# A change to a kernel

A Trainium2 kernel in Tile. Each change is traced through the code before it is run; then its result is given, and at the end why.

## The inputs

From the reference program:

~~~python
D_MODEL = 1024
BATCH = 1
SEQ = 1024
DEPTH = 1
EPS = 1e-6
A_WIDTH = 768
A_GROUPS = 4
A_GROUP_DIM = A_WIDTH // A_GROUPS
CHUNK = 128
B_PATTERNS = ((128, 1), (512, 4), (2048, 16))
B_GROUPS = len(B_PATTERNS)
B_HEADS_PER_GROUP = 4
B_HEADS = B_GROUPS * B_HEADS_PER_GROUP
B_HEAD_DIM = 64
B_QKV_WIDTH = B_HEADS * B_HEAD_DIM
B_OUT_WIDTH = B_HEADS_PER_GROUP * B_HEAD_DIM
BLOCK = 128
MEM_LEN = 256
M_HEADS = 4
M_HEAD_DIM = 128
M_WIDTH = M_HEADS * M_HEAD_DIM
N_BRANCHES = 3
REL_BUCKETS = 32
REL_MAX_DISTANCE = 2048
IN_SIZES = (A_WIDTH, A_WIDTH, A_WIDTH,
            B_QKV_WIDTH, B_QKV_WIDTH, B_QKV_WIDTH, B_OUT_WIDTH,
            M_WIDTH, M_WIDTH,
            N_BRANCHES * D_MODEL)
IN_TOTAL = sum(IN_SIZES)
kernel_name = "hybrid_sgu_dilated_memory_block"
_first_inputs = setup_inputs
_narrow_inputs = setup_inputs
~~~

The reference program's inputs, by name, type and shape:

~~~text
x: float32 [1, 1024, 1024]
mem: float32 [1, 256, 1024]
norm_w: float32 [1024]
w_in: float32 [1024, 8960]
gate_b: float32 [3, 1024]
a_v_norm_w: float32 [768]
a_v_norm_b: float32 [768]
a_spatial_w: float32 [4, 128, 128]
a_spatial_b: float32 [4, 128]
b_q_norm_w: float32 [64]
b_k_norm_w: float32 [64]
rel_bias: float32 [32, 12]
mem_norm_w: float32 [1024]
m_w_kv: float32 [1024, 1024]
m_q_norm_w: float32 [128]
m_k_norm_w: float32 [128]
proj_a: float32 [768, 1024]
proj_b: float32 [256, 1024]
proj_m: float32 [512, 1024]
w_out: float32 [1024, 1024]
~~~

## The kernel

This version passes the check below. Parts that the changes do not touch are left out, as marked.

~~~python
import math
from collections import deque
from contextlib import ExitStack
import numpy as np
import concourse.bass as bass
import concourse.tile as tile
from concourse import mybir
from concourse.masks import make_identity
from concourse._compat import with_exitstack
F32 = mybir.dt.float32
F32R = mybir.dt.float32r
I32 = mybir.dt.int32
AF = mybir.ActivationFunctionType
ALU = mybir.AluOpType
AX = mybir.AxisListType
PSUM = bass.MemoryType.PSUM
DRAM = bass.MemoryType.DRAM
P = 128
D = 1024
S = 1024
KT = D // P
EPS = 1e-6
NEG = -1e30
DIL = (1, 4, 16)
MEM = 256
AW = 768
PW = 384
WW = 512
PAIRS = 21
# ... lines 30 to 52 left out
):
    nc = tc.nc
    V, A, G, T = nc.vector, nc.scalar, nc.gpsimd, nc.tensor
    const = ctx.enter_context(tc.tile_pool(name="const", bufs=1))
    small = ctx.enter_context(tc.tile_pool(name="small", bufs=3))
    wpool = ctx.enter_context(tc.tile_pool(name="wpool", bufs=1))
    ps = ctx.enter_context(tc.tile_pool(name="ps", bufs=2, space=PSUM))
    dram = ctx.enter_context(tc.tile_pool(name="dram", bufs=1, space=DRAM))
    hstack = ExitStack()
    hpool = hstack.enter_context(tc.tile_pool(name="hpool", bufs=1))
    ident = const.tile([P, P], F32, name="ident")
    make_identity(nc, ident)
    ones = const.tile([P, P], F32, name="ones")
    V.memset(ones, 1.0)
    eps_c = const.tile([P, 1], F32, name="eps_c")
    V.memset(eps_c, EPS)
    warm = const.tile([P, 1], F32, name="warm")
    A.activation(out=warm, in_=eps_c, func=AF.Sqrt)
    colt = const.tile([P, 32], F32, name="colt")
# ... lines 72 to 74 left out
    wq8 = const.tile([P, 1], F32, name="wq8")
    gb = const.tile([P, 24], F32, name="gb")
    def load_consts():
        nc.sync.dma_start(out=colt, in_=cols)
        V.tensor_single_scalar(out=wq8, in_=colt[:, 16:17], scalar=0.125, op=ALU.mult)
        nc.sync.dma_start(out=gb, in_=gate_b)
        V.tensor_single_scalar(out=gb, in_=gb, scalar=0.5, op=ALU.mult)
    hh = hpool.tile([P, KT, S], F32R, name="hh")
    hl = hpool.tile([P, KT, S], F32R, name="hl")
    pages = []
    def page(shape, name, dtype=F32, tag="pg", **kw):
        return pages[-1].tile(shape, dtype, name=name, tag=tag, **kw)
    def rsqrt(a, n, scale):
        V.tensor_scalar(out=a, in0=a, scalar1=scale, scalar2=EPS, op0=ALU.mult, op1=ALU.add)
        y = small.tile([P, 32], F32, name="rs_y", tag="rs_y")[:, :n]
        t = small.tile([P, 32], F32, name="rs_t", tag="rs_t")[:, :n]
        V.tensor_single_scalar(out=y.bitcast(I32), in_=a.bitcast(I32), scalar=1, op=ALU.logical_shift_right)
        V.tensor_scalar(out=y.bitcast(I32), in0=y.bitcast(I32), scalar1=-1.0,
                        scalar2=float(0x5F3759DF), op0=ALU.mult, op1=ALU.add)
        for it in range(3):
            V.tensor_tensor(out=t, in0=y, in1=y, op=ALU.mult)
            V.tensor_tensor(out=t, in0=t, in1=a, op=ALU.mult)
            V.tensor_scalar(out=t, in0=t, scalar1=-0.5, scalar2=1.5, op0=ALU.mult, op1=ALU.add)
            V.tensor_tensor(out=a if it == 2 else y, in0=y, in1=t, op=ALU.mult)
    def split(hi, lo, y):
        A.copy(out=hi, in_=y)
        V.tensor_tensor(out=lo, in0=y, in1=hi.bitcast(F32), op=ALU.subtract)
    def raw(src, n, name):
        st = wpool.tile([P, WW], F32, name=f"ws_{name}", tag="ws", bufs=4)[:, :n]
        nc.sync.dma_start(out=st, in_=src)
        return st
    def parts(st, n, name):
        hi = wpool.tile([P, WW], F32R, name=f"wh_{name}", tag="wh", bufs=9)[:, :n]
        lo = wpool.tile([P, WW], F32R, name=f"wl_{name}", tag="wl", bufs=9)[:, :n]
        split(hi, lo, st)
        return hi, lo
    def piece(src, n, name):
        return parts(raw(src, n, name), n, name)
    def block(src, n, name):
        return [piece(src[:, k * n:(k + 1) * n], n, f"{name}_{k}") for k in range(KT)]
    def mm3(o, ah, al, bh, bl, first, last):
        T.matmul(o, lhsT=ah, rhs=bh, start=first, stop=False)
        T.matmul(o, lhsT=ah, rhs=bl, start=False, stop=False)
        T.matmul(o, lhsT=al, rhs=bh, start=False, stop=last)
    def load_cols(src, cw, name):
        n = cw // P
        kp = KT // n
        xs = []
        for i in range(n):
            xp = page([P, kp, cw], f"xs_{name}{i}")
            nc.sync.dma_start(out=xp, in_=src[:, i * kp * cw:(i + 1) * kp * cw].rearrange("p (k t) -> p k t", t=cw))
            xs.append(xp)
        return xs
    def squares(xs, cw, name, eng, levels=1):
        n = cw // P
        kp = KT // n
# ... lines 131 to 137 left out
        eng.tensor_tensor(out=s, in0=s, in1=sqs[1], op=ALU.add)
# ... lines 139 to 142 left out
    def sum_squares(sm, cw, name):
        s, m = sm
        pt = ps.tile([P, 512], F32, name=f"np_{name}", tag="tr")[:, :cw]
        for k in range(m):
            T.matmul(pt, lhsT=ones, rhs=s[:, k, :], start=k == 0, stop=k == m - 1)
        return pt
# ... lines 149 to 151 left out
        A.activation(out=rs, in_=pt, func=AF.Sqrt, scale=1.0 / D, bias=eps_c)
        V.reciprocal(out=rs, in_=rs)
# ... lines 154 to 163 left out
    def tok(ap3, k, g, j):
        d = DIL[g]
        if d == 1:
            return ap3[:, k, j * P:(j + 1) * P]
        if d == 4:
            r, b = divmod(j, 2)
            return ap3[:, k, 512 * b:512 * (b + 1)].rearrange("p (i r) -> p r i", r=4)[:, r, :]
        return ap3[:, k, :].rearrange("p (i r) -> p r i", r=8)[:, j, :]
    class Unit:
        pass
    scr_q = dram.tile([S, 512], F32, name="scr_q")
    mss = [const.tile([P, 16], F32, name=f"mss{hp}") for hp in range(2)]
    cstack = ExitStack()
    cpool = cstack.enter_context(tc.tile_pool(name="cpool", bufs=1, side="right"))
    th_ = [cpool.tile([P, 4, 512], F32R, name=f"th{w}") for w in range(4)]
    tl_ = [cpool.tile([P, 4, 512], F32R, name=f"tl{w}") for w in range(4)]
    with tc.tile_pool(name="spool", bufs=6, side="right") as spool:
# ... lines 181 to 183 left out
        def load_x(i):
            o = sum(widths[:i]) * KT
            xcs.append(load_cols(xT[:, o:o + widths[i] * KT], widths[i], f"x{i}"))
        sq_ = {}
        def square_x(i):
            sq_[i] = squares(xcs[i], widths[i], f"x{i}", G if i else V, 1 if i else 2)
        sm_ = {}
        def sum_x(i):
            sm_[i] = sum_squares(sq_[i], widths[i], f"x{i}")
        def norm_x(i):
            def dst(k0):
                if i < 2:
                    return tuple(h[:, k0:k0 + 4, 512 * i:512 * i + P] for h in (hh, hl))
                return tuple(h[:, k0:k0 + 4, :].rearrange("p k (b t) -> p k b t", b=2)[:, :, :, (i - 1) * P:i * P]
                             for h in (hh, hl))
            normalize(xcs[i], sm_[i], nw, dst, widths[i], f"x{i}", tag="rs", bufs=2)
# ... lines 200 to 212 left out
        def proj_mq(j, between=None):
            pt = ps.tile([P, 512], F32, name=f"pq_{j}", tag="pj", bufs=4)
            for k in range(KT):
                if k == 5 and between is not None:
                    sum_x(between)
                mm3(pt, tok(hh, k, 0, j), tok(hl, k, 0, j), wq_[k][0], wq_[k][1], k == 0, k == KT - 1)
            n = page([P, 512], f"qnat{j}", tag="qn", bufs=2)
            jk = page([P, P], f"qjk{j}", tag="jk", bufs=2)
            A.copy(out=n, in_=pt)
            for hd in range(4):
                A.activation(out=jk, in_=pt[:, hd * P:(hd + 1) * P], func=AF.Square,
                             accum_out=mss[hd // 2][:, 2 * j + hd % 2:2 * j + hd % 2 + 1])
            A.dma_start(out=scr_q[j * P:(j + 1) * P, :], in_=n)
# ... lines 226 to 259 left out
        proj_mq(7)
        pages.pop()
    scr_us = [dram.tile([P, S], F32, name=f"scr_us{i}") for i in range(6)]
    scr_zm = [dram.tile([P, S], F32, name=f"scr_zm{i}") for i in range(4)]
    scr_zb = [dram.tile([P, S], F32, name=f"scr_zb{i}") for i in range(2)]
    scr_g = [[dram.tile([P, S], F32, name=f"scr_g{br}{dt}") for dt in range(KT)] for br in range(3)]
    pairs = ([("u", i) for i in range(6)] + [("m", i) for i in range(2)] + [("b", 0)]
             + [("g", br, dt) for br in (1, 2, 0) for dt in range(0, KT, 2)])
    h11 = (hh[:, 0:4, 0:512], hl[:, 0:4, 0:512])
    h21 = (hh[:, 4:8, 0:512], hl[:, 4:8, 0:512])
    h22 = (hh[:, 4:8, 512:S], hl[:, 4:8, 512:S])
    rights = [h11, h21, (th_[1], tl_[1]), (th_[2], tl_[2]), (th_[0], tl_[0]), (th_[3], tl_[3]), h22]
    with tc.tile_pool(name="tpool", bufs=1, side="right") as tp:
        prepared = deque()
        steps = deque()
        def prep(i):
            w = {}
            def load(q):
                src = w_t[i][:, q * 512:(q + 1) * 512]
                if i % 2 == 0:
                    return raw(src, 512, f"t{i}{q}")
                st = tp.tile([P, 512], F32, name=f"wr_{i}{q}", tag="wr", bufs=4)
                nc.sync.dma_start(out=st, in_=src)
                return st
            def loads():
                w[11], w[12], w[21], w[22] = load(0), load(3), load(1), load(2)
            def out(st, q):
                prepared.append(parts(st, 512, f"t{i}_{q}"))
            def s1():
                w["s"] = tp.tile([P, 512], F32, name=f"s1_{i}", tag="s1")
                V.tensor_tensor(out=w["s"], in0=w[21], in1=w[22], op=ALU.add)
                V.tensor_tensor(out=w[21], in0=w[11], in1=w[21], op=ALU.subtract)
                V.tensor_tensor(out=w[11], in0=w["s"], in1=w[11], op=ALU.subtract)
                out(w[11], 1)
            def s6():
                V.tensor_tensor(out=w[12], in0=w[12], in1=w[11], op=ALU.subtract)
                out(w[12], 6)
            def first():
                out(w[11], 0)
            steps.extend([loads, first, lambda: out(w[12], 2), s1, lambda: out(w[21], 3), lambda: out(w["s"], 4),
                          lambda: out(w[22], 5), s6])
        def silu2(z, o, name):
            th = tp.tile([P, 512], F32, name=f"th_{name}", tag="th")
            A.activation(out=th, in_=z, func=AF.Tanh, scale=0.5)
            V.scalar_tensor_tensor(out=o, in0=th, scalar=1.0, in1=z, op0=ALU.add, op1=ALU.mult)
        def finish(kind, o, q, name):
            d = o[q // 2][:, 512 * (q % 2):512 * (q % 2) + 512]
            if kind[0] == "g":
                col = kind[1] * KT + kind[2] + q // 2
                A.activation(out=d, in_=d, func=AF.Tanh, scale=0.5, bias=gb[:, col:col + 1])
            elif kind[0] == "u" and q < 2:
                A.activation(out=d, in_=d, func=AF.Gelu)
            else:
                silu2(d, d, name)
            if kind[0] == "u" and q in (1, 2):
# ... lines 315 to 319 left out
        LOOK = 5
        for _ in range(LOOK + 1):
            steps.popleft()()
        for i, kind in enumerate(pairs):
            o = [tp.tile([P, S], F32, name=f"o{i}{c}", tag="o", bufs=3) for c in range(2)]
            sa, sab, sc_ = (tp.tile([P, 512], F32, name=f"s{c}{i}", tag=f"s{c}") for c in ("a", "ab", "c"))
            quarter = lambda q: o[q // 2][:, 512 * (q % 2):512 * (q % 2) + 512]
            def add(q, psum, s):
                V.tensor_tensor(out=quarter(q), in0=psum, in1=s, op=ALU.add)
                finish(kind, o, q, f"{i}{q}")
            for q in range(7):
# ... lines 331 to 335 left out
                acc = ps.tile([P, 512], F32, name=f"t{i}_{q}", tag="pj", bufs=4)
# ... lines 337 to 362 left out
    ypool = rstack.enter_context(tc.tile_pool(name="ypool", bufs=10, side="right"))
    pages.append(ypool)
    tab = const.tile([33, 12], F32, name="tab")
    scr_b = [dram.tile([4, P * PW], F32, name=f"scr_b{g}") for g in range(3)]
    ohs = []
    def bias_load():
        V.memset(tab[32:33, :], NEG)
        nc.sync.dma_start(out=tab[0:32, :], in_=rel)
        for g in range(3):
            ohs.append(page([33, PW], f"oh{g}"))
            nc.sync.dma_start(out=ohs[g], in_=onehot[:, g, :])
    def bias_rows(g):
        pb = ps.tile([P, 512], F32, name=f"pb{g}", tag="tr")
        T.matmul(pb[0:4, :PW], lhsT=tab[:, 4 * g:4 * g + 4], rhs=ohs[g], start=True, stop=True)
        br = page([4, PW], f"br{g}")
        V.tensor_copy(out=br, in_=pb[0:4, :PW])
        A.dma_start(out=scr_b[g].rearrange("h (q c) -> h q c", c=PW),
                    in_=br.unsqueeze(1).to_broadcast([4, P, PW]))
    att = ExitStack()
    ap_ = att.enter_context(tc.tile_pool(name="att", bufs=2, side="right"))
    oscr = [[dram.tile([S, 132], F32, name=f"oscr{g}{hp}") for hp in range(2)] for g in range(3)]
    queue = deque()
    pace = [0.0, 0.0]
    def spread(slots):
        pace[0], pace[1] = len(queue) / slots, 0.0
    def drain():
        while queue:
            queue.popleft()()
    def pump():
        pace[1] += pace[0]
        while pace[1] > 0.999 and queue:
            queue.popleft()()
            pace[1] -= 1.0
    def schedule(tiles, lags):
        stages = [f() for f in tiles]
        return [[stages[t - lags[q]][q] for q in range(len(lags) - 1, -1, -1) if 0 <= t - lags[q] < len(tiles)]
                for t in range(len(tiles) + lags[-1])]
    def stream(tiles, lags, start=(), wait=0):
        queue.extend(start)
        queue.extend([lambda: None] * wait)
        for step in schedule(tiles, lags):
            queue.extend(step)
    def proj_b(g, hp):
# ... lines 406 to 408 left out
        u.ss = small.tile([P, 32], F32, name=f"ss{g}{hp}", tag="ss")
        w = block(w_b[2 * g + hp], PW, f"b{g}{hp}")
        spread(64)
        for j in range(8):
            pt = ps.tile([P, 512], F32, name=f"pb_{g}{hp}{j}", tag="pj", bufs=4)
# ... lines 414 to 416 left out
            n = ap_.tile([P, 256], F32, name=f"nat_{g}{hp}{j}", tag="nat", bufs=11)
# ... lines 418 to 420 left out
            sq = ap_.tile([P, 256], F32, name=f"sq_{g}{hp}{j}", tag="sq")
# ... lines 422 to 431 left out
    def att_b_begin(u):
        g, hp = u.g, u.hp
        rsqrt(u.ss, 32, 1.0 / 64)
        u.bias = ap_.tile([P, 2, 256], F32, name=f"bias{g}{hp}", tag="bias")
        v = scr_b[g][2 * hp:2 * hp + 2, 127:127 + P * 383].rearrange("h (q c) -> q h c", c=383)
        c0 = 0 if g < 2 else 128
        G.dma_start(out=u.bias[:, :, c0:256], in_=v[:, :, c0:256])
    def att_b(u, j):
        g, hp = u.g, u.hp
        nm = f"{g}{hp}{j}"
        split = g < 2
        kc = (j % 4) * P
        prev = (g == 0 and j > 0) or (g == 1 and j % 2 == 1)
        nk = 2 if prev else 1
        W = nk * P
        c = Unit()
        def pn():
            n3 = u.nat[j].rearrange("p (a b) -> p a b", b=64)
            G.tensor_tensor(out=n3, in0=n3, in1=u.ss[:, 4 * j:4 * j + 4].unsqueeze(2).to_broadcast([P, 4, 64]),
                            op=ALU.mult)
        def s0():
            pt = ps.tile([P, 512], F32, name=f"qkt_{nm}", tag="tr")
            T.transpose(pt[:, 0:128], u.nat[j][:, 0:128], ident)
            T.transpose(pt[:, 128:256], u.nat[j][:, 128:256], ident)
            if j % 4 == 0:
                u.prev = getattr(u, "cur", None)
                u.cur = (ap_.tile([P, 512], F32R, name=f"kh_{nm}", tag="kh"),
                         ap_.tile([P, 512], F32R, name=f"kl_{nm}", tag="kl") if split else None)
            c.prev, (c.kh, c.kl) = u.prev, u.cur
            c.qh = qh = ap_.tile([P, 256], F32R, name=f"qh_{nm}", tag="qh", bufs=3)[:, :P]
            kh = c.kh[:, kc:kc + P]
            if split:
                c.ql = ap_.tile([P, 256], F32R, name=f"ql_{nm}", tag="ql", bufs=3)[:, :P]
# ... lines 465 to 473 left out
        def s1():
            c.pr = pr = ap_.tile([P, 2, 256], F32, name=f"pr_{nm}", tag="pr", bufs=4)
            c.ob = ob = ap_.tile([P, 132], F32, name=f"ob_{nm}", tag="ob", bufs=5)
            ng = small.tile([P, 2], F32, name=f"ng_{nm}", tag="ng")
            scs = []
            for e in range(2):
                r = slice(64 * e, 64 * e + 64)
                sc = ps.tile([P, 512], F32, name=f"sc_{nm}{e}", tag="sc")[:, :W]
                if not split:
                    T.matmul(sc, lhsT=c.qh[r].bitcast(F32), rhs=c.kh[r, kc:kc + P].bitcast(F32),
                             start=True, stop=True)
                elif prev and j % 4 == 0:
                    ph, pl = c.prev
                    mm3(sc[:, 0:128], c.qh[r], c.ql[r], ph[r, 384:512], pl[r, 384:512], True, True)
                    mm3(sc[:, 128:256], c.qh[r], c.ql[r], c.kh[r, 0:128], c.kl[r, 0:128], True, True)
                else:
                    ks = slice(kc - (nk - 1) * P, kc + P)
                    mm3(sc, c.qh[r], c.ql[r], c.kh[r, ks], c.kl[r, ks], True, True)
                scs.append(sc)
            for e in range(2):
                V.tensor_tensor_reduce(out=pr[:, e, :W], in0=scs[e], in1=u.bias[:, e, 256 - W:256], op0=ALU.add,
                                       op1=ALU.max, scale=1.0, scalar=-3e38, accum_out=ob[:, 128 + e:129 + e])
            V.tensor_single_scalar(out=ng, in_=ob[:, 128:130], scalar=-1.0, op=ALU.mult)
            for e in range(2):
                A.activation(out=pr[:, e, :W], in_=pr[:, e, :W], func=AF.Exp, bias=ng[:, e:e + 1],
                             accum_out=ob[:, 130 + e:131 + e])
        def s2():
            p2 = ps.tile([P, 512], F32, name=f"pt_{nm}", tag="tr")
            c.ph = ap_.tile([P, 512], F32R, name=f"pTh_{nm}", tag="pTh")
            c.pl = ap_.tile([P, 512], F32R, name=f"pTl_{nm}", tag="pTl")
            for b in range(nk):
                for e in range(2):
                    i = 2 * b + e
                    T.transpose(p2[:, i * P:(i + 1) * P], c.pr[:, e, b * P:(b + 1) * P], ident)
            A.copy(out=c.ph[:, :2 * W], in_=p2[:, :2 * W])
            V.tensor_tensor(out=c.pl[:, :2 * W], in0=p2[:, :2 * W], in1=c.ph[:, :2 * W].bitcast(F32),
                            op=ALU.subtract)
        def s3():
            po = ps.tile([P, 512], F32, name=f"po_{nm}", tag="tr")
# ... lines 513 to 526 left out
    def combine(yb, j):
        c = Unit()
        def load():
            c.cb = cb = page([P, 3, 2, 132], f"cb{j}")
            for hp in range(2):
                nc.sync.dma_start(out=cb[:, 0, hp, :], in_=oscr[0][hp][j * P:(j + 1) * P, :])
                v1 = oscr[1][hp].rearrange("(r i) c -> i r c", r=4)
                v2 = oscr[2][hp].rearrange("(r i) c -> i r c", r=8)
                nc.sync.dma_start(out=cb[:, 1, hp, :], in_=v1[32 * j:32 * j + 32])
                nc.sync.dma_start(out=cb[:, 2, hp, :], in_=v2[16 * j:16 * j + 16])
        def weights():
            cb = c.cb
            mx = small.tile([P, 4], F32, name=f"mx{j}", tag="mx")
            c.ew = ew = small.tile([P, 3, 2, 2], F32, name=f"ew{j}", tag="ew")
            dn = small.tile([P, 3, 2, 2], F32, name=f"dn{j}", tag="dn")
# ... lines 542 to 552 left out
        def sums():
            cb = c.cb
            for g in range(3):
                o4 = cb[:, g, :, 0:128].rearrange("p h (e d) -> p h e d", e=2)
                (V if g else G).tensor_tensor(out=o4, in0=o4, in1=c.ew[:, g].unsqueeze(3).to_broadcast([P, 2, 2, 64]),
                                              op=ALU.mult)
            ys = cb[:, 0, :, 0:128]
            V.tensor_tensor(out=ys, in0=ys, in1=cb[:, 1, :, 0:128], op=ALU.add)
            V.tensor_tensor(out=ys, in0=ys, in1=cb[:, 2, :, 0:128], op=ALU.add)
        def turn():
            pt = ps.tile([P, 512], F32, name=f"yt{j}", tag="tr")
            for hp in range(2):
                T.transpose(pt[:, hp * P:(hp + 1) * P], c.cb[:, 0, hp, 0:128], ident)
            for hp in range(2):
                A.copy(out=yb[hp][:, j * P:(j + 1) * P], in_=pt[:, hp * P:(hp + 1) * P])
        return load, weights, sums, turn
    MSC = 1.0 / math.sqrt(128.0)
    def kv_m(mh, ml):
        us = []
        ss = small.tile([P, 32], F32, name="kss", tag="ss")
        nat = []
        def project(w, b, name):
            pt = ps.tile([P, 512], F32, name=f"{name}{b}", tag="pj", bufs=4)
            for k in range(KT):
                c = slice(b * P, (b + 1) * P)
                mm3(pt, mh[k // 4][:, k % 4, c], ml[k // 4][:, k % 4, c], w[k][0], w[k][1], k == 0, k == KT - 1)
                pump()
            return pt
        w = block(w_kv[0], 512, "kvk")
        for b in range(2):
            pt = project(w, b, "pk")
            for hp in range(2):
                n = ap_.tile([P, 256], F32, name=f"knat_{hp}{b}", tag="nat", bufs=11)
                sq = ap_.tile([P, 256], F32, name=f"ksq_{hp}{b}", tag="sq")
# ... lines 587 to 599 left out
        for b in range(2):
            pt = project(w, b, "pv")
            v = ap_.tile([P, 512], F32, name=f"mv_{b}", tag="mv")
# ... lines 603 to 605 left out
        for hp in range(2):
# ... lines 607 to 610 left out
            u.kh = ap_.tile([P, 2, 256], F32R, name=f"mkh{hp}", tag="kh")
            u.kl = ap_.tile([P, 2, 256], F32R, name=f"mkl{hp}", tag="kl")
            for b in range(2):
                pt = ps.tile([P, 512], F32, name=f"kt_{hp}{b}", tag="tr")[:, :256]
# ... lines 615 to 623 left out
    def att_m(u, j):
# ... lines 625 to 627 left out
        def pl():
            c.nat = ap_.tile([P, 256], F32, name=f"mnat_{hp}{j}", tag="nat", bufs=11)
            nc.sync.dma_start(out=c.nat, in_=scr_q[j * P:(j + 1) * P, 256 * hp:256 * hp + 256])
        def pn():
            n3 = c.nat.rearrange("p (a b) -> p a b", b=128)
            G.tensor_tensor(out=n3, in0=n3, in1=u.ss[:, 2 * j:2 * j + 2].unsqueeze(2).to_broadcast([P, 2, 128]),
                            op=ALU.mult)
        def s0():
            pt = ps.tile([P, 512], F32, name=f"qt_{nm}", tag="tr")[:, :256]
            for e in range(2):
                T.transpose(pt[:, e * P:(e + 1) * P], c.nat[:, e * P:(e + 1) * P], ident)
            c.qh = ap_.tile([P, 256], F32R, name=f"qh_{nm}", tag="qh", bufs=3)
            c.ql = ap_.tile([P, 256], F32R, name=f"ql_{nm}", tag="ql", bufs=3)
            A.activation(out=c.qh, in_=pt, func=AF.Copy, scale=wmq)
            V.scalar_tensor_tensor(out=c.ql, in0=pt, scalar=wmq, in1=c.qh.bitcast(F32),
                                   op0=ALU.mult, op1=ALU.subtract)
        def s1():
            c.pr = pr = ap_.tile([P, 2, 256], F32, name=f"pr_{nm}", tag="pr", bufs=4)
            st = small.tile([P, 4], F32, name=f"st_{nm}", tag="st")
            for e in range(2):
                sc = ps.tile([P, 512], F32, name=f"sc_{nm}{e}", tag="sc")[:, :256]
                r = slice(e * P, (e + 1) * P)
                mm3(sc, c.qh[:, r], c.ql[:, r], u.kh[:, e, :], u.kl[:, e, :], True, True)
                V.tensor_reduce(out=st[:, e:e + 1], in_=sc, op=ALU.max, axis=AX.X)
                V.tensor_single_scalar(out=st[:, e:e + 1], in_=st[:, e:e + 1], scalar=-MSC, op=ALU.mult)
                A.activation(out=pr[:, e, :], in_=sc, func=AF.Exp, bias=st[:, e:e + 1], scale=MSC,
                             accum_out=st[:, 2 + e:3 + e])
            V.reciprocal(out=st[:, 2:4], in_=st[:, 2:4])
            G.tensor_tensor(out=pr, in0=pr, in1=st[:, 2:4].unsqueeze(2).to_broadcast([P, 2, 256]), op=ALU.mult)
        def s2():
            p2 = ps.tile([P, 512], F32, name=f"pt_{nm}", tag="tr")
            c.pT = ap_.tile([P, 512], F32, name=f"pT_{nm}", tag="pTh" if j % 2 else "pTl")
            for b in range(2):
                for e in range(2):
                    i = 2 * b + e
                    T.transpose(p2[:, i * P:(i + 1) * P], c.pr[:, e, b * P:(b + 1) * P], ident)
            (A.copy if j % 2 else V.tensor_copy)(out=c.pT, in_=p2)
        def s3():
            po = ps.tile([P, 512], F32, name=f"po_{nm}", tag="tr")[:, :256]
            for e in range(2):
                for b in range(2):
                    i = 2 * b + e
                    T.matmul(po[:, e * P:(e + 1) * P], lhsT=u.v[b][:, e * P:(e + 1) * P],
                             rhs=c.pT[:, i * P:(i + 1) * P], start=b == 0, stop=b == 1)
            for e in range(2):
                V.tensor_copy(out=u.y[e][:, j * P:(j + 1) * P], in_=po[:, e * P:(e + 1) * P])
# ... lines 674 to 691 left out
    scr_v = dram.tile([S, AW], F32, name="scr_v")
    def load_page(src, name):
        t = page([P, S], name)
        nc.sync.dma_start(out=t, in_=src)
        return t
    def z_mul(y, z):
        for i in range(2):
            t = slice(512 * i, 512 * i + 512)
            V.scalar_tensor_tensor(out=y[:, t], in0=z[:, t], scalar=0.5, in1=y[:, t], op0=ALU.mult, op1=ALU.mult)
# ... lines 701 to 703 left out
    def start_m(u):
        u.y = [page([P, S], f"ym{u.hp}{e}") for e in range(2)]
    def load_z(key, src):
        zs[key] = [load_page(t, f"z{key}{e}") for e, t in enumerate(src)]
    cs = schedule([(lambda j=j: combine(yb, j)) for j in range(8)], (0, 2, 3, 5))
# ... lines 709 to 717 left out
    queue.extend(lambda hp=hp: rsqrt(mss[hp], 16, 1.0 / 128) for hp in range(2))
# ... lines 719 to 722 left out
    LATE = 13
    spread(8 * LATE)
    ybs, yms = [], []
    def split_pages(y, name):
        h, l = page([P, S], f"{name}h", F32R), page([P, S], f"{name}l", F32R)
        split(h, l, y)
        return h, l
    VV = []
    def load_v(i):
        VV.append(page([P, KT, P], f"VV{i}"))
        nc.sync.dma_start(out=VV[i], in_=scr_v[:, i * P:(i + 1) * P].rearrange("(j p) c -> p j c", p=P))
    n = 0
    for hb in range(2):
        w = block(w_av[hb], PW, f"av{hb}")
        for j in range(8):
            if n == LATE:
                drain()
                att.close()
                t2 = rstack.enter_context(tc.tile_pool(name="t2", bufs=13, side="right"))
                pages.append(t2)
                for i in range(3):
                    load_v(i)
                early = [load_page(scr_g[1][dt], f"tg1{dt}") for dt in range(2)]
                ybs = [split_pages(yb[e], f"yb{e}") for e in range(2)]
            n += 1
            pt = ps.tile([P, 512], F32, name=f"pa{hb}{j}", tag="pj", bufs=4)[:, :PW]
            for k in range(KT):
                mm3(pt, tok(hh, k, 0, j), tok(hl, k, 0, j), w[k][0], w[k][1], k == 0, k == KT - 1)
                pump()
            vst = ap_.tile([P, 512], F32, name=f"vst{hb}{j}", tag="bias")[:, :PW] if n <= LATE else \
                page([P, PW], f"vst{hb}{j}")
            A.copy(out=vst, in_=pt)
            A.dma_start(out=scr_v[j * P:(j + 1) * P, hb * PW:(hb + 1) * PW], in_=vst)
    hstack.close()
    t1 = ctx.enter_context(tc.tile_pool(name="t1", bufs=1))
    def p1(shape, name, tag, bufs):
        return t1.tile(shape, F32, name=name, tag=tag, bufs=bufs)
    merged = [p1([P, S], f"merged{dt}", "mg", 8) for dt in range(KT)]
    mhl = [None] * KT
    def gates(br, wp, nk, ys):
        ahead = deque()
        def prepare(dt):
            if br == 1 and early:
                tg = early.pop(0)
            else:
                tg = p1([P, S], f"tg{br}{dt}", "tg", 3)
                nc.sync.dma_start(out=tg, in_=scr_g[br][dt])
            wk_ = []
            for k0 in range(0, nk, 4):
                n = min(4, nk - k0)
                ph, pl = piece(wp[dt][:, k0 * P:(k0 + n) * P], n * P, f"p{br}{dt}{k0}")
                wk_ += [(ph[:, c * P:(c + 1) * P], pl[:, c * P:(c + 1) * P]) for c in range(n)]
            ahead.append((tg, wk_))
        prepare(0)
        for dt in range(KT):
            if dt + 1 < KT:
                prepare(dt + 1)
            tg, wk_ = ahead.popleft()
            for i in range(2):
                t = slice(512 * i, 512 * i + 512)
                pp = ps.tile([P, 512], F32, name=f"pp{br}{dt}{i}", tag="pj", bufs=4)
                for k in range(nk):
                    mm3(pp, wk_[k][0], wk_[k][1], ys[k][0][:, t], ys[k][1][:, t], k == 0, k == nk - 1)
                    pump()
                m = merged[dt][:, t]
                if br == 1:
                    V.scalar_tensor_tensor(out=m, in0=tg[:, t], scalar=1.0, in1=pp, op0=ALU.add, op1=ALU.mult)
                else:
                    V.scalar_tensor_tensor(out=tg[:, t], in0=tg[:, t], scalar=1.0, in1=pp, op0=ALU.add, op1=ALU.mult)
                    (G if br else V).tensor_tensor(out=m, in0=m, in1=tg[:, t], op=ALU.add)
            if br == 0:
                mhl[dt] = hi, lo = mpage(f"mh{dt}"), mpage(f"ml{dt}")
                A.activation(out=hi, in_=merged[dt], func=AF.Copy, scale=0.5)
                V.scalar_tensor_tensor(out=lo, in0=merged[dt], scalar=0.5, in1=hi.bitcast(F32),
                                       op0=ALU.mult, op1=ALU.subtract)
    def a_parts(i):
        if i % 3 == 1:
            return [(0, 64, i // 3 * 2), (64, P, i // 3 * 2 + 1)]
        return [(0, P, i * P // 192)]
    spw = p1([P, 4, P], "spw", "spw", 1)
    nc.sync.dma_start(out=spw, in_=sp_w)
    bsb = p1([P, 4 * P], "bsb", "xr", 3)
    nc.sync.dma_start(out=bsb, in_=sp_b.rearrange("g t -> (g t)").partition_broadcast(P))
    off = p1([P, 6, P], "off", "off", 1)
    for g in range(4):
        G.affine_select(out=spw[:, g, :], in_=spw[:, g, :], pattern=[[1, P]], compare_op=ALU.is_ge,
                        fill=0.0, base=0, channel_multiplier=-1)
    mv = small.tile([P, KT, 2], F32, name="mv")
    bst = p1([P, KT, 6, 6], "bst", "bst", 1)
    rs = small.tile([P, 32], F32, name="lrs", tag="ss")
    yas = []
    def offsets():
        prs = ps.tile([P, 512], F32, name="prs", tag="tr")
        T.matmul(prs, lhsT=ones, rhs=spw.rearrange("p g t -> p (g t)"), start=True, stop=True)
        for i in range(6):
            for a, b, g in a_parts(i):
                V.scalar_tensor_tensor(out=off[a:b, i, :], in0=prs[a:b, g * P:(g + 1) * P], scalar=lnb[a:b, i:i + 1],
                                       in1=bsb[a:b, g * P:(g + 1) * P], op0=ALU.mult, op1=ALU.add)
    def gelu(i, h):
        h = range(4 * h, 4 * h + 4)
        A.activation(out=VV[i][:, h[0]:h[0] + 4, :], in_=VV[i][:, h[0]:h[0] + 4, :], func=AF.Gelu)
        for j in h:
            V.bn_stats(out=bst[:, j, i, :], in_=VV[i][:, j, :])
    def stats():
        for j in range(8):
            V.bn_aggr(out=mv[:, j, :], in_=bst[:, j, :, :])
        V.tensor_copy(out=rs[:, :8], in_=mv[:, :, 1])
        rsqrt(rs[:, :8], 8, 1.0)
        V.scalar_tensor_tensor(out=rs[:, 8:16], in0=mv[:, :, 0], scalar=-1.0, in1=rs[:, :8], op0=ALU.mult, op1=ALU.mult)
    def vhat(i):
        for j in range(8):
            A.activation(out=VV[i][:, j, :], in_=VV[i][:, j, :], func=AF.Identity, scale=rs[:, j:j + 1],
                         bias=rs[:, 8 + j:9 + j])
    def spatial(i):
        c = Unit()
        def load():
            c.us = p1([P, S], f"us{i}", "us", 2)
            nc.sync.dma_start(out=c.us, in_=scr_us[i])
            vhat(i)
        def half(h):
# ... lines 843 to 845 left out
            pm = ps.tile([P, 512], F32, name=f"mx{i}{h}", tag="sc")
# ... lines 847 to 859 left out
    def ym_split(i):
        y = mu[i // 2].y[i % 2]
        yms.append(split_m(y, f"ym{i}"))
    def split_m(y, name):
        h, l = (ypool.tile([P, S], F32R, name=f"{name}{c}", tag="pg") for c in "hl")
        split(h, l, y)
        return h, l
    for i in range(4):
        queue.append(lambda i=i: ym_split(i))
    for i in range(6):
        if i < 3:
            queue.append(lambda i=i: load_v(i + 3))
        queue.extend([lambda i=i, h=h: gelu(i, h) for h in range(2)])
    queue.extend([offsets, stats])
    stream([(lambda i=i: spatial(i)) for i in range(6)], (0, 1, 2))
    spread(92)
    gates(1, w_pb, 2, ybs)
    gates(2, w_pm, 4, yms)
    drain()
    mcount = [0]
    def mpage(name):
        mcount[0] += 1
        return (ypool if mcount[0] <= 10 else t2).tile([P, S], F32R, name=name, tag="pg")
    gates(0, w_pa, 6, yas)
    off = 0
    for bi, n in enumerate((384, 384, 256)):
        w = block(w_o[:, off * KT:(off + n) * KT], n, f"o{bi}")
        for j in range(8):
            xr = p1([P, 512], f"xr{bi}{j}", "xr", 3)[:, :n]
            nc.sync.dma_start(out=xr, in_=x[j * P:(j + 1) * P, off:off + n])
            pt = ps.tile([P, 512], F32, name=f"pout{bi}{j}", tag="pj", bufs=4)[:, :n]
            for k in range(KT):
                mm3(pt, mhl[k][0][:, j * P:(j + 1) * P], mhl[k][1][:, j * P:(j + 1) * P], w[k][0], w[k][1],
                    k == 0, k == KT - 1)
            V.tensor_tensor(out=xr, in0=pt, in1=xr, op=ALU.add)
            nc.sync.dma_start(out=out[j * P:(j + 1) * P, off:off + n], in_=xr)
        off += n
    rstack.close()
def _onehot():
    c = np.arange(PW)
    step = 255 - c
    oh = np.zeros((33, 3, PW), np.float32)
    for g, d in enumerate(DIL):
        ok = (step >= 0) & (step <= 128)
        if d == 16:
            ok &= step % 2 == 0
        dist = np.maximum(step, 0) * (d if d < 16 else 8)
        df = np.maximum(dist, 1).astype(np.float32)
        large = 16 + (np.log(df / np.float32(16)) / np.float32(math.log(2048 / 16)) * np.float32(16)).astype(np.int32)
        bucket = np.where(dist < 16, dist, np.minimum(large, 31))
        oh[np.where(ok, bucket, 32), g, c] = 1.0
    return oh
def _tiles(w):
    n = w.shape[1]
    return np.ascontiguousarray(w.reshape(-1, P, n).transpose(1, 0, 2).reshape(P, -1))
def kernel(**inputs):
# ... lines 916 to 922 left out
        w, np.cumsum([768, 768, 768, 768, 768, 768, 256, 512, 512]).tolist(), axis=1)
    pair = lambda a, u: a[:, u * 128:(u + 1) * 128]
    w_b = np.stack([_tiles(np.concatenate([pair(bq, u), pair(bk, u), pair(bv, u)], 1)) for u in range(6)])
    kv = i["m_w_kv"]
    w_kv = np.stack([_tiles(kv[:, :512]), _tiles(kv[:, 512:])])
    w_av = np.stack([_tiles(av[:, :384]), _tiles(av[:, 384:])])
    ct = lambda a: [a[:, c:c + 128] for c in range(0, a.shape[1], 128)]
    g3 = [gt[:, c * 1024:(c + 1) * 1024] for c in range(3)]
    seq = [t for uz in zip(ct(au), ct(az)) for t in uz] + ct(mz) + ct(bz) + ct(g3[1]) + ct(g3[2]) + ct(g3[0])
    quad = lambda a: a.reshape(4, P, P).transpose(1, 0, 2).reshape(P, 512)
    w_t = np.stack([np.concatenate([quad(seq[c][:512]), quad(seq[c + 1][:512]), quad(seq[c + 1][512:]),
                                    quad(seq[c][512:])], 1) for c in range(0, len(seq), 2)])
    pj = lambda a: np.stack([_tiles(t) for t in ct(a)])
    wo = i["w_out"]
    w_o = np.concatenate([_tiles(wo[:, 0:384]), _tiles(wo[:, 384:768]), _tiles(wo[:, 768:1024])], 1)
    col = lambda a: a.reshape(-1, P).T
    twice = lambda a: np.concatenate([a, a])[:, None]
    cols = np.concatenate([col(i["norm_w"]), col(i["mem_norm_w"]), twice(i["b_q_norm_w"]), twice(i["b_k_norm_w"]),
                           i["m_q_norm_w"][:, None], i["m_k_norm_w"][:, None],
                           col(i["a_v_norm_w"]), col(i["a_v_norm_b"])], 1)
    xt, mt = i["x"][0].T, i["mem"][0].T
    arrays = {
        "xT": np.concatenate([_tiles(t) for t in [xt[:, 0:128], xt[:, 512:640]] + [
            np.concatenate([xt[:, a:a + 128], xt[:, a + 512:a + 640]], 1) for a in (128, 256, 384)]], 1),
        "x": i["x"][0], "memT": np.concatenate([_tiles(mt[:, :128]), _tiles(mt[:, 128:])], 1),
        "w_b": w_b, "w_mq": _tiles(mq), "w_kv": w_kv, "w_av": w_av, "w_t": w_t,
        "w_pm": pj(i["proj_m"]), "w_pb": pj(i["proj_b"]), "w_pa": pj(i["proj_a"]), "w_o": w_o,
        "cols": cols, "gate_b": col(i["gate_b"].reshape(-1)),
        "sp_w": i["a_spatial_w"].transpose(2, 0, 1), "sp_b": i["a_spatial_b"],
# ... lines 952 to 955 left out
    for name, a in arrays.items():
        a = np.ascontiguousarray(a)
        feeds[f"in_{name}"] = a
        args.append(nc.dram_tensor(f"in_{name}", a.shape, _mybir.dt.from_np(a.dtype), kind="ExternalInput").ap())
    args.append(nc.dram_tensor("out_0", (S, D), _mybir.dt.float32, kind="ExternalOutput").ap())
# ... lines 961 to 965 left out
~~~

## The check

Each version is built for the chip and then run in the instruction-level simulator with its race detector on. The run must end, and the outputs must be finite and agree with the reference within bounds. A version can fail by a data race, a semaphore race, a deadlock, NaN or inf, wrong values, a read of memory that it has not written, or a refusal by the build. The simulator fills memory that was never written with NaN and refuses most reads of bytes that still belong to an earlier tile. Tile gives a tile its slot at its first write; tiles of one tag take their slots in the order in which the code first writes them, while other ready work may be reordered; a deadlock over slots is found when the kernel is built. The race detector takes semaphore waits and drains, with what follows from them, as order. Queue order serves between TensorE's matmuls and transposes, except in the row-tile case below; on another engine it does not order a compute instruction's write after an earlier compute instruction's read, whatever the distance. It also counts as data races, when nothing orders them, two engines on one PSUM bank and 32-partition quadrant, reads included; two matmuls from different row tiles of one tiling mode into one bank and quadrant; and two Pool instructions in which different Q7 cores both read or both write the same 16 partitions, the cores being counted from each operand's start partition. A wait on an engine's compute instruction covers its earlier compute instructions. Most reads of SBUF or PSUM bytes last written under another tensor's name are refused, padding included.

## Change 1, to the kernel above

~~~diff
--- before.py
+++ after.py
@@ -259,6 +259,21 @@
         proj_mq(3)
         proj_mq(7)
         pages.pop()
+    def prepare_left(load, extra, ready):
+        w = {}
+        def loads():
+            w[11], w[12], w[21], w[22] = load(0), load(3), load(1), load(2)
+        def s2():
+            w["s"] = extra()
+            V.tensor_tensor(out=w["s"], in0=w[21], in1=w[22], op=ALU.add)
+            V.tensor_tensor(out=w[21], in0=w[11], in1=w[21], op=ALU.subtract)
+            V.tensor_tensor(out=w[11], in0=w["s"], in1=w[11], op=ALU.subtract)
+            ready(w[11], 2)
+        def s6():
+            V.tensor_tensor(out=w[12], in0=w[12], in1=w[11], op=ALU.subtract)
+            ready(w[12], 6)
+        return [loads, lambda: ready(w[11], 0), lambda: ready(w[12], 1), s2, lambda: ready(w[21], 3),
+                lambda: ready(w["s"], 4), lambda: ready(w[22], 5), s6]
     scr_us = [dram.tile([P, S], F32, name=f"scr_us{i}") for i in range(6)]
     scr_zm = [dram.tile([P, S], F32, name=f"scr_zm{i}") for i in range(4)]
     scr_zb = [dram.tile([P, S], F32, name=f"scr_zb{i}") for i in range(2)]
@@ -272,8 +287,7 @@
     with tc.tile_pool(name="tpool", bufs=1, side="right") as tp:
         prepared = deque()
         steps = deque()
-        def prep(i):
-            w = {}
+        def load_t(i):
             def load(q):
                 src = w_t[i][:, q * 512:(q + 1) * 512]
                 if i % 2 == 0:
@@ -281,23 +295,10 @@
                 st = tp.tile([P, 512], F32, name=f"wr_{i}{q}", tag="wr", bufs=4)
                 nc.sync.dma_start(out=st, in_=src)
                 return st
-            def loads():
-                w[11], w[12], w[21], w[22] = load(0), load(3), load(1), load(2)
-            def out(st, q):
-                prepared.append(parts(st, 512, f"t{i}_{q}"))
-            def s1():
-                w["s"] = tp.tile([P, 512], F32, name=f"s1_{i}", tag="s1")
-                V.tensor_tensor(out=w["s"], in0=w[21], in1=w[22], op=ALU.add)
-                V.tensor_tensor(out=w[21], in0=w[11], in1=w[21], op=ALU.subtract)
-                V.tensor_tensor(out=w[11], in0=w["s"], in1=w[11], op=ALU.subtract)
-                out(w[11], 1)
-            def s6():
-                V.tensor_tensor(out=w[12], in0=w[12], in1=w[11], op=ALU.subtract)
-                out(w[12], 6)
-            def first():
-                out(w[11], 0)
-            steps.extend([loads, first, lambda: out(w[12], 2), s1, lambda: out(w[21], 3), lambda: out(w["s"], 4),
-                          lambda: out(w[22], 5), s6])
+            return load
+        def prep(i):
+            steps.extend(prepare_left(load_t(i), lambda: tp.tile([P, 512], F32, name=f"s1_{i}", tag="s1"),
+                                      lambda st, q: prepared.append(parts(st, 512, f"t{i}_{q}"))))
         def silu2(z, o, name):
             th = tp.tile([P, 512], F32, name=f"th_{name}", tag="th")
             A.activation(out=th, in_=z, func=AF.Tanh, scale=0.5)
@@ -754,18 +755,19 @@
             A.copy(out=vst, in_=pt)
             A.dma_start(out=scr_v[j * P:(j + 1) * P, hb * PW:(hb + 1) * PW], in_=vst)
     hstack.close()
-    t1 = ctx.enter_context(tc.tile_pool(name="t1", bufs=1))
-    def p1(shape, name, tag, bufs):
-        return t1.tile(shape, F32, name=name, tag=tag, bufs=bufs)
-    merged = [p1([P, S], f"merged{dt}", "mg", 8) for dt in range(KT)]
-    mhl = [None] * KT
-    def gates(br, wp, nk, ys):
+    tm = ctx.enter_context(tc.tile_pool(name="tm", bufs=1))
+    astack = ExitStack()
+    t1 = astack.enter_context(tc.tile_pool(name="t1", bufs=1))
+    def p1(shape, name, tag, bufs, pool=None, dtype=F32):
+        return (pool or t1).tile(shape, dtype, name=name, tag=tag, bufs=bufs)
+    merged = [p1([P, S], f"merged{dt}", "mg", 8, tm) for dt in range(KT)]
+    def gates(br, wp, nk, ys, order=tuple(range(KT)), done=None):
         ahead = deque()
         def prepare(dt):
             if br == 1 and early:
                 tg = early.pop(0)
             else:
-                tg = p1([P, S], f"tg{br}{dt}", "tg", 3)
+                tg = p1([P, S], f"tg{br}{dt}", "tg", 3, tm)
                 nc.sync.dma_start(out=tg, in_=scr_g[br][dt])
             wk_ = []
             for k0 in range(0, nk, 4):
@@ -773,10 +775,10 @@
                 ph, pl = piece(wp[dt][:, k0 * P:(k0 + n) * P], n * P, f"p{br}{dt}{k0}")
                 wk_ += [(ph[:, c * P:(c + 1) * P], pl[:, c * P:(c + 1) * P]) for c in range(n)]
             ahead.append((tg, wk_))
-        prepare(0)
-        for dt in range(KT):
-            if dt + 1 < KT:
-                prepare(dt + 1)
+        prepare(order[0])
+        for n, dt in enumerate(order):
+            if n + 1 < KT:
+                prepare(order[n + 1])
             tg, wk_ = ahead.popleft()
             for i in range(2):
                 t = slice(512 * i, 512 * i + 512)
@@ -789,19 +791,16 @@
                     V.scalar_tensor_tensor(out=m, in0=tg[:, t], scalar=1.0, in1=pp, op0=ALU.add, op1=ALU.mult)
                 else:
                     V.scalar_tensor_tensor(out=tg[:, t], in0=tg[:, t], scalar=1.0, in1=pp, op0=ALU.add, op1=ALU.mult)
-                    (G if br else V).tensor_tensor(out=m, in0=m, in1=tg[:, t], op=ALU.add)
-            if br == 0:
-                mhl[dt] = hi, lo = mpage(f"mh{dt}"), mpage(f"ml{dt}")
-                A.activation(out=hi, in_=merged[dt], func=AF.Copy, scale=0.5)
-                V.scalar_tensor_tensor(out=lo, in0=merged[dt], scalar=0.5, in1=hi.bitcast(F32),
-                                       op0=ALU.mult, op1=ALU.subtract)
+                    (V if (br, dt) == (0, 7) else G).tensor_tensor(out=m, in0=m, in1=tg[:, t], op=ALU.add)
+            if done is not None:
+                done(dt)
     def a_parts(i):
         if i % 3 == 1:
             return [(0, 64, i // 3 * 2), (64, P, i // 3 * 2 + 1)]
         return [(0, P, i * P // 192)]
     spw = p1([P, 4, P], "spw", "spw", 1)
     nc.sync.dma_start(out=spw, in_=sp_w)
-    bsb = p1([P, 4 * P], "bsb", "xr", 3)
+    bsb = p1([P, 4 * P], "bsb", "mt", 2)
     nc.sync.dma_start(out=bsb, in_=sp_b.rearrange("g t -> (g t)").partition_broadcast(P))
     off = p1([P, 6, P], "off", "off", 1)
     for g in range(4):
@@ -876,24 +875,121 @@
     gates(1, w_pb, 2, ybs)
     gates(2, w_pm, 4, yms)
     drain()
-    mcount = [0]
-    def mpage(name):
-        mcount[0] += 1
-        return (ypool if mcount[0] <= 10 else t2).tile([P, S], F32R, name=name, tag="pg")
-    gates(0, w_pa, 6, yas)
-    off = 0
-    for bi, n in enumerate((384, 384, 256)):
-        w = block(w_o[:, off * KT:(off + n) * KT], n, f"o{bi}")
-        for j in range(8):
-            xr = p1([P, 512], f"xr{bi}{j}", "xr", 3)[:, :n]
-            nc.sync.dma_start(out=xr, in_=x[j * P:(j + 1) * P, off:off + n])
-            pt = ps.tile([P, 512], F32, name=f"pout{bi}{j}", tag="pj", bufs=4)[:, :n]
-            for k in range(KT):
-                mm3(pt, mhl[k][0][:, j * P:(j + 1) * P], mhl[k][1][:, j * P:(j + 1) * P], w[k][0], w[k][1],
-                    k == 0, k == KT - 1)
-            V.tensor_tensor(out=xr, in0=pt, in1=xr, op=ALU.add)
-            nc.sync.dma_start(out=out[j * P:(j + 1) * P, off:off + n], in_=xr)
-        off += n
+    astack.close()
+    tq = ctx.enter_context(tc.tile_pool(name="tq", bufs=1))
+    places = ([lambda n: ypool.tile([P, 2, 512], F32R, name=n, tag="pg")] * 10
+              + [lambda n: p1([P, 2, 512], n, "pg", 3, tq, F32R)] * 3
+              + [lambda n: t2.tile([P, 2, 512], F32R, name=n, tag="pg")]
+              + [lambda n: p1([P, 2, 512], n, "mg", 8, tm, F32R)] * 4
+              + [lambda n: t2.tile([P, 2, 512], F32R, name=n, tag="pg")] * 10)
+    spare = ([lambda n: t2.tile([P, 2, 512], F32R, name=n, tag="pg")] * 2
+             + [lambda n: p1([P, 2, 512], n, "mg", 8, tm, F32R)] * 2
+             + [lambda n: p1([P, 2, 512], n, "tg", 3, tm, F32R)])
+    right_o = {}
+    left_o = {}
+    osteps = {}
+    def half_split(y, name):
+        t = places.pop(0)(name)
+        A.activation(out=t[:, 0, :], in_=y, func=AF.Copy, scale=0.5)
+        V.scalar_tensor_tensor(out=t[:, 1, :], in0=y, scalar=0.5, in1=t[:, 0, :].bitcast(F32),
+                               op0=ALU.mult, op1=ALU.subtract)
+        return t
+    def right_sums(dt):
+        if dt < 4:
+            return
+        k = dt - 4
+        b11, b12 = merged[k][:, 0:512], merged[k][:, 512:S]
+        b21, b22 = merged[dt][:, 0:512], merged[dt][:, 512:S]
+        eng = G if k < 3 else V
+        for q, b in ((0, b11), (1, b21)):
+            right_o[q, k] = half_split(b, f"ro{q}{k}")
+        eng.tensor_tensor(out=b11, in0=b12, in1=b11, op=ALU.subtract)
+        eng.tensor_tensor(out=b12, in0=b22, in1=b12, op=ALU.subtract)
+        right_o[6, k] = half_split(b22, f"ro6{k}")
+        eng.tensor_tensor(out=b22, in0=b22, in1=b11, op=ALU.subtract)
+        eng.tensor_tensor(out=b21, in0=b21, in1=b22, op=ALU.subtract)
+        for q, b in ((2, b22), (3, b12), (4, b11), (5, b21)):
+            right_o[q, k] = half_split(b, f"ro{q}{k}")
+    def left_o_steps(c, kh):
+        def load(q):
+            src = w_o[c, kh][:, q * 512:(q + 1) * 512]
+            if kh == 0:
+                return raw(src, 512, f"o{c}{kh}{q}")
+            st = p1([P, 512], f"wr_o{c}{kh}{q}", "wr", 4, tq)
+            nc.sync.dma_start(out=st, in_=src)
+            return st
+        def ready(st, q):
+            n = 2 * q + kh
+            if n < 9:
+                left_o[q, kh] = parts(st, 512, f"o{c}{kh}{q}")
+            else:
+                t = spare[n - 9](f"wo{c}{kh}{q}")
+                split(t[:, 0, :], t[:, 1, :], st)
+                left_o[q, kh] = (t[:, 0, :], t[:, 1, :])
+        return prepare_left(load, lambda: p1([P, 512], f"so{c}{kh}", "s1", 1, tq), ready)
+    def next_steps(c, q):
+        for kh in range(2):
+            osteps[c][kh][q]()
+    def begin(c):
+        osteps[c] = [left_o_steps(c, kh) for kh in range(2)]
+        next_steps(c, 0)
+    def merged_done(dt):
+        right_sums(dt)
+        if dt == 6:
+            begin(0)
+        elif dt == 3:
+            for q in range(1, 4):
+                next_steps(0, q)
+    gates(0, w_pa, 6, yas, (0, 4, 1, 5, 2, 6, 3, 7), merged_done)
+    done = 3
+    for c in range(2):
+        for j in range(4):
+            xr = p1([P, 2, 512], f"xr{c}{j}", "tg", 3, tm)
+            for h in range(2):
+                nc.sync.dma_start(out=xr[:, h, :], in_=x[512 * h + j * P:512 * h + (j + 1) * P, 512 * c:512 * c + 512])
+            sm = p1([P, 4, 256], f"sm{c}{j}", "mg", 8, tm)
+            sa, sab, s7 = sm[:, 0, :], sm[:, 1, :], sm[:, 2, :]
+            t = slice(j * P, (j + 1) * P)
+            def add(o, a, b):
+                V.tensor_tensor(out=o, in0=a, in1=b, op=ALU.add)
+            def gadd(o, b):
+                G.tensor_tensor(out=o, in0=o, in1=b, op=ALU.add)
+            for q in range(7):
+                if c == 0 and j == 0:
+                    while done < min(q + 3, 7):
+                        done += 1
+                        next_steps(0, done)
+                acc = ps.tile([P, 512], F32, name=f"po{c}{j}{q}", tag="pj", bufs=4)[:, :256]
+                for k in range(4):
+                    r, (lh, ll) = right_o[q, k], left_o[q, k // 2]
+                    w = slice(256 * (k % 2), 256 * (k % 2) + 256)
+                    mm3(acc, r[:, 0, t], r[:, 1, t], lh[:, w], ll[:, w], k == 0, k == 3)
+                if c == 0 and j == 3:
+                    if q == 0:
+                        begin(1)
+                    next_steps(1, q + 1)
+                o11, o21, o12, o22 = xr[:, 0, 0:256], xr[:, 0, 256:512], xr[:, 1, 0:256], xr[:, 1, 256:512]
+                if q == 0:
+                    A.copy(out=sa, in_=acc)
+                    gadd(o11, sa)
+                elif q == 1:
+                    add(o11, acc, o11)
+                elif q == 2:
+                    add(sab, acc, sa)
+                elif q == 3:
+                    add(s7, acc, sab)
+                    gadd(o22, s7)
+                    gadd(o21, s7)
+                elif q == 4:
+                    add(sab, acc, sab)
+                    add(o22, acc, o22)
+                    gadd(o12, sab)
+                elif q == 5:
+                    add(o21, acc, o21)
+                    nc.sync.dma_start(out=out[j * P:(j + 1) * P, 512 * c:512 * c + 512], in_=xr[:, 0, :])
+                else:
+                    add(o12, acc, o12)
+                    nc.sync.dma_start(out=out[512 + j * P:512 + (j + 1) * P, 512 * c:512 * c + 512], in_=xr[:, 1, :])
     rstack.close()
 def _onehot():
     c = np.arange(PW)
@@ -934,7 +1030,10 @@
                                     quad(seq[c][512:])], 1) for c in range(0, len(seq), 2)])
     pj = lambda a: np.stack([_tiles(t) for t in ct(a)])
     wo = i["w_out"]
-    w_o = np.concatenate([_tiles(wo[:, 0:384]), _tiles(wo[:, 384:768]), _tiles(wo[:, 768:1024])], 1)
+    quad_o = lambda k, c: wo[k:k + 256, c:c + 256].reshape(2, P, 256).transpose(1, 0, 2).reshape(P, 512)
+    w_o = np.stack([np.stack([np.concatenate([quad_o(256 * kh + 512 * kb, 512 * c + 256 * cb)
+                                              for kb, cb in ((0, 0), (0, 1), (1, 1), (1, 0))], 1)
+                              for kh in range(2)]) for c in range(2)])
     col = lambda a: a.reshape(-1, P).T
     twice = lambda a: np.concatenate([a, a])[:, None]
     cols = np.concatenate([col(i["norm_w"]), col(i["mem_norm_w"]), twice(i["b_q_norm_w"]), twice(i["b_k_norm_w"]),
~~~

### Trace

1. Inventory, in diff order.
 - Hunk 1 adds `prepare_left`: `loads` plus seven `ready` steps, one of them computing S1, S3 and S2.
 - Hunks 2 and 3 rebuild `prep(i)` on it. Tags are `ws`, `wr`, `s1`, `wh`, `wl`.
 - Hunk 4 adds pool `tm` (`mg` 8, `tg` 3), puts `t1` in `astack`, and gives `gates` an `order` and a `done` callback.
 - Hunk 5 moves the merged additions to G except for (0, 7), drops the `mhl` split, and puts `bsb` in tag `mt`.
 - Hunk 6 closes `astack` and opens `tq` (`pg` 3, `wr` 4, `s1` 1). It adds `places`, `spare`, `right_sums`, `left_o_steps`, `merged_done`, and a seven-product output loop in `pj` banks.
 - Hunk 7 repacks `w_o` as (2, 2, 128, 2048).

2. Does the shared helper change the old transform stage? The old append order was w11, w12, S2, S3, S1, w22, S4. The new list gives `ready(w[11], 0)`, `ready(w[12], 1)`, S2, w21, s, w22, S4. Only name suffixes differ, and `prepared` receives the same sequence.

3. Is the algebra of the last product right? Left forms are q0 A11, q1 A12, q2 S2=A21+A22-A11, q3 S3=A11-A21, q4 S1, q5 A22, q6 A12-S2. Right forms are q0 B11, q1 B21, q6 B22 (taken before it is overwritten), q4 T1=B12-B11, q3 T3=B22-B12, q2 T2=B22-T1, q5 B21-T2. The outputs come to:
 - o11 = x+P0+P1.
 - sab = P0+P2, and s7 = sab+P3.
 - o22 = x+s7+P4, and o21 = x+s7+P5.
 - o12 = x+sab+P4+P6.
 These are Winograd's sums with the sign of T4 absorbed, so the values are right.

4. Packing: `quad_o` is stored in the order (k0,c0), (k0,c1), (k1,c1), (k1,c0). `load(0), load(3), load(1), load(2)` then gives 11, 12, 21, 22 as W[k0,c0], W[k1,c0], W[k0,c1], W[k1,c1]. For k=3, `left_o[q, 1]` with columns 256:512 holds rows 384..511 of each half, and `right_o[q, 3]` comes from merged 3 and 7. The indices agree. `xr[:, 0]` is tokens 0..511 and `xr[:, 1]` is tokens 512..1023, which matches both stores.

5. New operands: `gadd` and the merged additions on G read SBUF only (`sa`, `s7`, `sab`, `xr`, `merged`, `tg`). `acc` and `pp` are read by V or A only. Each V add takes one PSUM input. The GpSimd rule holds.

6. Space beside the new pools, per partition:
 - `tm` 11*4096 = 45056.
 - `tq` 3*4096+4*2048+2048 = 22528.
 - `wpool` (4+9+9)*2048 = 45056.
 - `ypool` 40960.
 - `t2` 13*4096 = 53248.
 The sum is 206848. The Trainium skill's SBUF page gives about 208 KiB usable, so about 6,000 bytes remain. Printed `const` tiles take about 1.4 KiB and printed `small` tags about 1.8 KiB. The total is not exact, but the printed part fits.

7. `places` holds 10+3+1+4+10 = 28 entries for 4*7 splits. dt=4 uses ypool 0-6. dt=5 uses ypool 7-9, three of `tq`, and one of `t2`. dt=6 uses four `mg` slots, freed by merged 0, 4, 1, 5, then three of `t2`. dt=7 uses seven of `t2`. Whether `t2` has slots during `gates(0)` depends on where `yas` lie, in the left-out part of `half`. This stays open, and nothing is rested on it.

8. Next, `ws`, which has `bufs=4`. `gates` feeds it through `piece`, and so does `left_o_steps` for kh=0 through `raw`. The trips of `gates(0, w_pa, 6, yas, (0, 4, 1, 5, 2, 6, 3, 7), merged_done)` run as follows:
 - First trip: `prepare(0)` and `prepare(4)` each make two pieces (nk=6, k0=0 and 4), so two `ws` and two `wh`/`wl` each.
 - Trip n=5, dt=6: `prepare(order[6])` = `prepare(3)`, then the matmuls, then `done(6)`, hence `begin(0)`. `next_steps(0, 0)` runs `loads` for kh=0 and kh=1. kh=0 writes four `ws` tiles; kh=1 writes four `wr` tiles in `tq`.
 - Trip n=6, dt=3: `prepare(order[7])` = `prepare(7)` writes two more `ws` tiles (p07 k0=0 and 4), then two `wh`/`wl` pairs. `done(3)` then issues steps 1 to 3.
 - Trip n=7, dt=7: its matmuls read the p07 pieces.

9. Can the two p07 `ws` tiles obtain a slot? Within the tag they come after the four output-weight tiles, which fill all four slots. A slot returns after the last reader of one of those four:
 - w21: `ready(w[21], 3)`, step 4.
 - w22: `ready(w[22], 5)`, step 6.
 - w11 and w12: `s6`, step 7.
 Each of these waits on a `parts` or `spare` write. The earliest is step 4 of kh=0, where `n = 2*3+0 = 6 < 9`, so it calls `parts` and first-writes a `wh` and a `wl` tile.

10. Could that step run early, since the scheduler may reorder ready work? Tiles of one tag are first written in code order. `wh` order is p03, p03, p07, p07, o q0 kh0, o q0 kh1, and so on up to q3 kh0. Every `wh` tile of the output weights follows p07's. p07's `wh` is written by `split` from the p07 raw tile, whose DMA needs a `ws` slot. The circle is: p07 `ws` needs the release of an output `ws` tile; that release needs its q=3 `wh` write at the earliest; that needs the p07 `wh` write; that needs p07 `ws`.

11. Do other releases open it? The p03 raws are already freed to make room for the four. `wr` in `tq` relieves kh=1 only. Even the q=0 split of kh=0, which would not free w11 anyway (S2 and `s6` read it later), sits behind p07 in `wh`. The old transform stage had no foreign user of `ws` between `loads` and `s6`, so the helper is harmless there. The fault comes from `begin(0)` at dt=6, one `prepare` before the last. Calling it after trip n=6 would put p07 first, but the printed order is the other one.

12. Second column half: `begin(1)` runs at j=3, q=0 of c=0, when the c=0 raws have passed `s6`. `spare` reuse there follows the q order of the matmuls. No second circle is seen.

13. Weighing: algebra, packing and operand rules close, and the printed space fits with a few KiB to spare. The slot circle over `ws` and `wh` depends on no timing and on no left-out line, so it is met on every schedule, while the kernel is built. The forecast is a deadlock over slots.

Verdict before the run: it deadlocks (chance of passing: 6 in 100).

### Result

The version deadlocked.

~~~text
DeadlockException: Deadlock detected!
Tile wr_o110_11581 (needed by I-11582, InstDMACopy from kernel.py::919) is waiting for a slot of tag 'wr' of pool 'tq' (bufs=4); all of that tag's slots are held by wr_o010_11037, wr_o011_11041, wr_o012_11043, wr_o013_11039.
Tile ws_p070_11047 (needed by I-11048, InstDMACopy from kernel.py::104) is waiting for a slot of tag 'ws' of pool 'wpool' (bufs=4); all of that tag's slots are held by ws_o000_11029, ws_o001_11033, ws_o002_11035, ws_o003_11031.
Tile so01_11125 (needed by I-11126, InstTensorTensor from kernel.py::268) is waiting for a slot of tag 's1' of pool 'tq' (bufs=1); all of that tag's slots are held by so00_11117.
Tile ro32_11020 (needed by I-11021, InstActivation from kernel.py::893) is waiting for a slot of tag 'pg' of pool 't2' (bufs=13); all of that tag's slots are held by ro51_10889, yah0_10215, yah1_10282, yah2_10357, yah3_10421, yah4_10488, yah5_10555, yal0_10216, yal1_10283, yal2_10358, yal3_10422, yal4_10489, yal5_10556.
If the tiles on a line above must be live at the same time, raise bufs= for their tag or give some of them another tag.
  line 1060, in kernel: with _tile.TileContext(nc) as tc:
~~~

## Trying a fix

The `ws_p070` line is the circle of trace steps 8 to 11, set off by `begin(0)` at dt=6. The `so01` line shows a second circle, which the trace missed. `so00` holds the one `s1` slot until `ready(w["s"], 4)` of kh=0, whose `wh` write comes, in code order, after the q=2 write of kh=1. That write needs `so01`. `next_steps` interleaves the halves, so two sums must live at once. `wr_o110` and `ro32` wait downstream: the latter for `yah`/`yal`, read until dt=7. A repair must load after `prepare(7)` and supply two sum slots. Printed SBUF pools leave little room, while PSUM tag `sc` has two idle banks, and the sum is used by V and A only.

~~~diff
--- before.py
+++ after.py
@@ -927,5 +927,5 @@
                 split(t[:, 0, :], t[:, 1, :], st)
                 left_o[q, kh] = (t[:, 0, :], t[:, 1, :])
-        return prepare_left(load, lambda: p1([P, 512], f"so{c}{kh}", "s1", 1, tq), ready)
+        return prepare_left(load, lambda: ps.tile([P, 512], F32, name=f"so{c}{kh}", tag="sc"), ready)
     def next_steps(c, q):
         for kh in range(2):
@@ -936,7 +936,6 @@
     def merged_done(dt):
         right_sums(dt)
-        if dt == 6:
+        if dt == 3:
             begin(0)
-        elif dt == 3:
             for q in range(1, 4):
                 next_steps(0, q)
~~~

The p07 raws now precede the output raws, so the last products finish and free twelve `t2` slots. Those serve ten remaining right forms and two spares beside `ro51`: 13 in all. Before step 4, `wh` holds at most two p07 tiles and six output tiles of nine. Both sums have banks, and each V instruction takes one PSUM input. The risks are a hidden circle or a space or accuracy fault in the never-run last product; the counts found argue against the circle. Chance of passing: 83 in 100.

The patched version passed the check.

The run confirms that the two edits together close both circles for the check; neither was tested alone, and the patched version was not run on a chip. The patch cures the fault. It gives up one trip of overlap for the output-weight loads and takes the two `sc` banks.

"A repair must load after `prepare(7)`" is too strong: a separate slot for p07's raw tiles would break that circle too. Two sum slots are not the only remedy either: splitting kh=0's sum before kh=1's sum is formed would break the second circle.

## Why change 1 failed

The rule is this: tiles of one tag get slots in the order of their first writes in the code, and a slot returns only after its tile's last access, here by its last reader. If raw tiles hold every slot of a tag, at least one of them must therefore be releasable before the piece that waits for a slot is split. Here none is, because of the orders in `wh` and `t2`. Before the change, each `piece` of the last product split its raw tile at once, so the orders of `ws` and `wh` agreed.

The second circle has its own rule: where two copies of a staged helper are interleaved, a scratch tile that lives across stages needs a slot per copy, unless the first copy's last read can run before the second copy's first write. Here it cannot, because of the order in `wh`. The old transform stage finished one `prep(i)` chain's sum before the next began, so its one `s1` slot sufficed. `next_steps` runs each stage for both halves, and the second half's sum is written before the first half's is last read.

On a chip. The build stops while the instructions are being ordered, so no program exists and nothing reaches a chip.

The trace in hindsight. Steps 8 to 11 decided it and found the `ws` circle, but missed the `s1` one.

Step 10, "that release needs its q=3 `wh` write at the earliest", passes over w22: n=10, so its last split takes `spare[1]` in `t2`, not `wh`. That way out is closed too. In the code order of `t2`, `spare[1]` comes after the splits of dt=7, such as `ro13`, which reads merged 7 and so needs p07. The release of w11 and w12 does not need the q=3 write either: `s6` waits for their q=0 and q=1 splits, whose `wh` writes also come after p07's.

Step 12, "No second circle is seen", is false: the sums of the two halves form one, complete in printed lines.

Step 13, "depends on no timing and on no left-out line", holds for the `ws` circle once that order in `t2` is added. Step 7 left open where the `yas` tiles lie, and the message settles it: they hold twelve of the thirteen slots of `t2`. The patched version leaves the order of those splits as it was and passes, so that wait was only a consequence.

Step 1, "Hunk 7 repacks `w_o`", is false: that is the eighth hunk. What it lists under hunks 5 and 6 is likewise in the sixth and seventh.

To carry over. When a staged prefetch is moved into a loop sharing its tags, list first writes per tag in code order and find each held tile's last reader and that reader's destination slot. Where two copies of a staged helper are interleaved, do the same for its single-slot scratch tag.
